# A change to a kernel

A Trainium2 kernel in raw Bass. Each change is traced through the code before it is run; then its result is given, and at the end why.

## The inputs

From the reference program:

~~~python
D_MODEL = 1024
BATCH = 1
SEQ = 256
DEPTH = 1
HEAD_DIM = 64
N_HEADS_DSA = 8
N_HEADS_MOBA = 8
N_IDX_HEADS = 4
IDX_DIM = 64
DSA_TOPK = 256
MOBA_BLOCK = 256
MOBA_TOPK = 3
N_BUCKETS = 32
MAX_DISTANCE = 128
D_FF = 2816
Q_BLOCK = 128
MOBA_Q_CHUNK = 32
EPS = 1e-6
W_DSA = N_HEADS_DSA * HEAD_DIM
W_MOBA = N_HEADS_MOBA * HEAD_DIM
W_IDX_Q = N_IDX_HEADS * IDX_DIM
SPLIT_SIZES = (W_DSA, W_DSA, W_DSA, W_MOBA, W_MOBA, W_MOBA, W_IDX_Q, IDX_DIM, N_IDX_HEADS, 2 * D_MODEL)
SPLIT_POINTS = tuple(int(v) for v in np.cumsum(SPLIT_SIZES)[:-1])
D_IN = int(sum(SPLIT_SIZES))
DEPTH_2 = 2
N_MIXERS = 2
N_MLA_LAYERS = (DEPTH_2 + 1) // 2
N_SB_LAYERS = DEPTH_2 // 2
BLOCK_Q = 128
MLA_HEADS = 8
MLA_Q_LORA = 384
MLA_KV_LORA = 256
MLA_NOPE = 128
MLA_ROPE = 64
MLA_V = 128
ROPE_THETA = 10000.0
POS_OFFSET_MAX = 4096
SB_HEADS = 8
SB_HEAD_DIM = D_MODEL // SB_HEADS
MEM_LEN = 256
MEM_HEADS = 4
MEM_HEAD_DIM = 128
D_FF_2 = 4 * D_MODEL
NEG_BIG = -1e30
_drawn_inputs = setup_inputs
def setup_inputs(seed=0):
    out = dict(first_inputs(seed))
    for name, value in second_inputs(seed + 1).items():
        if name != "x":
            out[name + "_2"] = value
    return out
def setup_inputs(seed=0):
    import zlib
    import numpy as np
    out = dict(_drawn_inputs(seed))
    spreads = {}
    factors = {'ffn1_norm': 3.446,
     'mix_norm': 3.247,
     'b_gate': 6.108,
     'q_norm_dsa': 8.0,
     'k_norm_dsa': 8.0,
     'q_norm_moba': 8.0,
     'k_norm_moba': 8.0,
     'ffn2_norm': 6.235,
     'rel_bias': 3.632,
     'norm_mix_2': 4.822,
     'norm_cross_2': 8.0,
     'norm_mem_2': 8.0,
     'norm_final_2': 7.877,
     'mla_g_q_2': 8.0,
     'mla_g_kv_2': 8.0,
     'norm_mlp_2': 8.0}
    for name, (base, spread) in spreads.items():
        noise = np.random.default_rng([zlib.crc32(name.encode()), seed]).standard_normal(out[name].shape)
        drawn = base * np.exp(spread * noise) if base else spread * noise
        out[name] = __import__('jax').numpy.asarray(drawn.astype(out[name].dtype))
    for name, factor in factors.items():
        out[name] = (out[name] * factor).astype(out[name].dtype)
    return out
~~~

## The kernel

This version passes the check below. Parts that the changes do not touch are left out, as marked.

~~~python
from contextlib import ExitStack
import numpy as np
import concourse.bass as bass
from concourse import mybir
F32 = mybir.dt.float32
F32R = mybir.dt.float32r
I32 = mybir.dt.int32
ALU = mybir.AluOpType
ACT = mybir.ActivationFunctionType
AX = mybir.AxisListType
P = 128
S = 256
NT = S // P
D = 1024
KC = D // P
TW = 512
NB = D // TW
RING = 4
# ... lines 19 to 32 left out
NORMS = ["ffn1", "mix", "ffn2", "mla", "mem0", "cross0", "mlp0", "sb", "mem1", "cross1", "mlp1", "final"]
NORM = {n: i for i, n in enumerate(NORMS)}
RMS_AT = {n: i + 1 for i, n in enumerate(n for n in NORMS if not n.startswith("mem"))}
# ... lines 36 to 38 left out
def weight_plan():
    plan, at = [], {}
    def add(section, array, tiles, width=TW):
        at.setdefault(section, len(plan))
        first = sum(1 for c in plan if c[0] == array)
        plan.extend((array, first + i, n, width) for i, n in enumerate(tiles))
# ... lines 45 to 67 left out
        for part in ("values", "keys"):
# ... lines 69 to 83 left out
def constants():
# ... lines 85 to 96 left out
    for x, (d, b) in enumerate(zip(dist, t5_buckets(dist))):
# ... lines 98 to 111 left out
    last = down[n - 1:].reshape(1, P, tiles // NB, NB, TW).transpose(0, 1, 3, 2, 4).reshape(1, P, tiles, TW)
# ... lines 113 to 170 left out
        self.sem, self.n = sem, 0
# ... lines 172 to 175 left out
def build(nc, dram, out):
    ctx = ExitStack()
    with ctx:
        def sb(name, shape, dt=F32):
            return ctx.enter_context(nc.sbuf_tensor(name, shape, dt))
        def sem(name):
            return ctx.enter_context(nc.semaphore(name))
        w_raw = sb("w_raw", [P, RING, 4 * TW])
        whi = sb("whi", [P, RING, 4 * TW], F32R)
        wlo = sb("wlo", [P, RING, 4 * TW], F32R)
        h = sb("h", [P, NT, D])
        xt_h = sb("xt_h", [P, KC, S], F32R)
        xt_l = sb("xt_l", [P, KC, S], F32R)
# ... lines 189 to 223 left out
        pos = sb("pos", [P, 4])
        ps = ctx.enter_context(nc.psum_tensor("ps", [P, 8, TW], F32))
# ... lines 226 to 246 left out
        xt_hi = sem("xt_hi")
# ... lines 248 to 291 left out
        def split_hi(act, n):
# ... lines 293 to 299 left out
            nc.scalar.activation(whi[:, s, 0:tiles * width], w_raw[:, s, 0:tiles * width],
                                 ACT.Copy).then_inc(w_hi, 1)
        def split_lo(dve, n):
# ... lines 303 to 305 left out
            nc.vector.tensor_tensor(wlo[:, s, 0:tiles * width], w_raw[:, s, 0:tiles * width],
                                    whi[:, s, 0:tiles * width].bitcast(F32), ALU.subtract).then_inc(w_lo, 1)
        def first_hi(act, n):
            for tile, full in ((0, tile_hi), (1, w_hi)):
# ... lines 310 to 313 left out
                cols = slice(tile * TW, (tile + 1) * TW)
                nc.scalar.activation(whi[:, n, cols], w_raw[:, n, cols], ACT.Copy).then_inc(full, 1)
        def first_lo(dve, n):
            for tile, full, done in ((0, tile_hi, tile_lo), (1, w_hi, w_lo)):
                cols = slice(tile * TW, (tile + 1) * TW)
                dve.wait_ge(full, n + 1)
                nc.vector.tensor_tensor(wlo[:, n, cols], w_raw[:, n, cols], whi[:, n, cols].bitcast(F32),
                                        ALU.subtract).then_inc(done, 1)
        def part_lo(dve, n, tiles, part):
            _, _, count, width = PLAN[n]
            cols = (slice(0, tiles * width), slice(tiles * width, count * width))[part]
            if part == 0:
                dve.wait_ge(w_hi, n + 1)
            nc.vector.tensor_tensor(wlo[:, slot_of(n), cols], w_raw[:, slot_of(n), cols],
                                    whi[:, slot_of(n), cols].bitcast(F32), ALU.subtract)\
                .then_inc((tile_lo, w_lo)[part], 1)
        def take_part(pe, n):
            pe.wait_ge(w_hi, n + 1)
            pe.wait_ge(tile_lo, in_parts[n])
        def next_hi(act, n):
            if n + RING < len(PLAN):
                split_hi(act, n + RING)
        def next_lo(dve, n):
            if n + RING < len(PLAN):
                split_lo(dve, n + RING)
        def take_chunk(pe, n):
            pe.wait_ge(w_hi, n + 1)
            pe.wait_ge(w_lo, n + 1)
        def mm3(acc, hi, lo, s, j, width, start, stop):
            c = slice(j * width, (j + 1) * width)
            nc.tensor.matmul(acc, hi, whi[:, s, c], start=start, stop=False)
            nc.tensor.matmul(acc, hi, wlo[:, s, c], start=False, stop=False)
            return nc.tensor.matmul(acc, lo, whi[:, s, c], start=False, stop=stop)
        def norm_banks(name):
            return bankT + bankD[0]
        def turned_by(name, pair):
            return 4 * sum(not n.startswith("mem") for n in NORMS[1:NORM[name]]) + pair + 1
        def source_ready(eng, name, block):
            updates = [n for n in NORMS[:NORM[name]] if not n.startswith("mem")]
            eng.wait_ge(h_ready, 4 * len(updates) - (2 if block == 0 else 0))
        def norm_tensor(pe, name, half, pairs=(0, 1)):
            for pair, bank in [(2 * half + p, norm_banks(name)[2 * half + p]) for p in pairs]:
                if pair % 2 == 0:
                    source_ready(pe, name, pair // 2)
                for j in range(2):
                    for t in range(NT):
                        k = 2 * pair + j
                        last = nc.tensor.transpose(bank[:, j * S + t * P:j * S + (t + 1) * P],
                                                   h[:, t, k * P:(k + 1) * P], ident)
                last.then_inc(xt_ps, 1)
        def norm_scalar(act, name, half):
            for pair in (2 * half, 2 * half + 1):
                pair_scalar(act, name, pair)
        def pair_scalar(act, name, pair):
            act.wait_ge(xt_ps, turned_by(name, pair))
            bank = norm_banks(name)[pair]
            for j in range(2):
                k = 2 * pair + j
                last = nc.scalar.activation(xt_h[:, k], bank[:, j * S:(j + 1) * S], ACT.Copy,
                                            scale=gain[:, 8 * NORM[name] + k:8 * NORM[name] + k + 1])
            last.then_inc(xt_hi, 1)
        def turned_source(eng, name, pair):
            if name == "ffn1":
                eng.wait_ge(x_in[pair], 16)
                return x_t, x_gain
            eng.wait_ge(mem_in, 2 * 16)
            return mem_t, gain[:, 8 * NORM[name]:8 * NORM[name] + KC]
        def laid_scalar(act, name, pair):
            src, gains = turned_source(act, name, pair)
            for k in (2 * pair, 2 * pair + 1):
                last = nc.scalar.activation(xt_h[:, k], src[:, k], ACT.Copy,
                                            scale=gains[:, k:k + 1])
            last.then_inc(xt_hi, 1)
        def laid_vector(dve, name, pair):
            src, gains = turned_source(dve, name, pair)
            dve.wait_ge(xt_hi, 4 * NORM[name] + pair + 1)
            for k in (2 * pair, 2 * pair + 1):
                last = nc.vector.scalar_tensor_tensor(
                    out=xt_l[:, k], in0=src[:, k], scalar=gains[:, k:k + 1],
                    in1=xt_h[:, k].bitcast(F32), op0=ALU.mult, op1=ALU.subtract)
            last.then_inc(xt_lo, 1)
        def x_squares_scalar(act):
            for pair in range(4):
                nc.scalar.activation(x_sq[:, 2 * pair:2 * pair + 2], x_t[:, 2 * pair:2 * pair + 2], ACT.Square,
                                     scale=D ** -0.5).then_inc(ms_ready, 1)
        def x_sums_vector(dve):
            total = score[:]
            for pair in range(1, 4):
                dve.wait_ge(ms_ready, pair + 1)
                first = x_sq[:, 0:2] if pair == 1 else total
                own(dve, dve_own, nc.vector.tensor_tensor(total, first, x_sq[:, 2 * pair:2 * pair + 2], ALU.add))
            nc.vector.tensor_tensor(total[:, 0], total[:, 0], total[:, 1], ALU.add).then_inc(x_root, 1)
        def x_root_vector(dve):
            dve.wait_ge(x_root, 2)
            rsqrt(dve, ms[:, 0:2], rs[:, 0:2], 1.0, EPS, 2, source=x_means).then_inc(rs_ready, 1)
        def x_mean_tensor(pe):
            pe.wait_ge(x_root, 1)
            for t in range(NT):
                last = nc.tensor.matmul(x_means[:, t:t + 1], score[:, 0, t * P:(t + 1) * P], one[:, 0:1],
                                        start=True, stop=True)
            last.then_inc(x_root, 1)
        def rms_scalar(act, name):
            c = 2 * NORM[name]
            source_ready(act, name, 1)
            for t in range(NT):
                last = nc.scalar.activation(lg[:, :, :].rearrange("p a n -> p (a n)"), h[:, t], ACT.Square,
                                            scale=D ** -0.5, accum_out=ms[:, c + t:c + t + 1])
                if t == 0:
                    own(act, act_own, last)
            last.then_inc(ms_ready, 1)
        def root_vector(dve, name):
            c = 2 * NORM[name]
            dve.wait_ge(ms_ready, RMS_AT[name] + 3)
            rsqrt(dve, ms[:, c:c + 2], rs[:, c:c + 2], 1.0, EPS, 2).then_inc(rs_ready, 1)
        def rsqrt(dve, x, y, scale, eps, n, parts=None, source=None):
            a = newton[:, 0:n]
            if parts:
                own(dve, dve_own, nc.vector.scalar_tensor_tensor(out=x, in0=parts[0], scalar=eps, in1=parts[1],
                                                                 op0=ALU.add, op1=ALU.add))
            else:
                own(dve, dve_own, nc.vector.tensor_scalar(x, x if source is None else source, scale, eps,
                                                          ALU.mult, ALU.add))
            own(dve, dve_own, nc.vector.tensor_scalar(a.bitcast(I32), x.bitcast(I32), 1, None,
                                                      ALU.arith_shift_right))
            own(dve, dve_own, nc.vector.tensor_scalar(y.bitcast(I32), a.bitcast(I32), -1.0, float(0x5f3759df),
                                                      ALU.mult, ALU.add))
            for step in range(3):
                own(dve, dve_own, nc.vector.scalar_tensor_tensor(out=a, in0=y, scalar=-0.5, in1=y,
                                                                 op0=ALU.mult, op1=ALU.mult))
                own(dve, dve_own, nc.vector.tensor_tensor(a, a, x, ALU.mult))
                last = nc.vector.scalar_tensor_tensor(out=y, in0=a, scalar=1.5, in1=y,
                                                      op0=ALU.add, op1=ALU.mult)
                if step < 2:
                    own(dve, dve_own, last)
            return last
        def norm_vector(dve, name, half):
            for pair in (2 * half, 2 * half + 1):
                pair_vector(dve, name, pair)
        def pair_vector(dve, name, pair):
            k0, hi, lo, bank = 4 * NORM[name], xt_h, xt_l, norm_banks(name)[pair]
            dve.wait_ge(xt_hi, k0 + pair + 1)
            for j in range(2):
                k = 2 * pair + j
                g = gain[:, 8 * NORM[name] + k:8 * NORM[name] + k + 1]
                last = nc.vector.scalar_tensor_tensor(
                    out=lo[:, k], in0=bank[:, j * S:(j + 1) * S], scalar=g,
                    in1=hi[:, k].bitcast(F32), op0=ALU.mult, op1=ALU.subtract)
            last.then_inc(xt_lo, 1)
        def xt_ready(pe, name, k):
            pe.wait_ge(xt_lo, 4 * NORM[name] + k // 2 + 1)
        def rms(name, t):
            return rs[:, 2 * NORM[name] + t:2 * NORM[name] + t + 1]
        def residual_vector(dve, full, scale, block, full0=0):
            for t in range(NT):
                dve.wait_ge(full, full0 + NT * block + t + 1)
                hb = h[:, t, block * TW:(block + 1) * TW]
                factor = scale(t) if callable(scale) else scale
                nc.vector.scalar_tensor_tensor(out=hb, in0=bankD[t][block], scalar=factor, in1=hb,
                                               op0=ALU.mult, op1=ALU.add).then_inc(h_ready, 1)
        def tail_scalar(act, chunks, following):
            for n in chunks[:-1]:
                next_hi(act, n)
            norm_scalar(act, following, 0)
            norm_scalar(act, following, 1)
            rms_scalar(act, following)
        def tail_vector(dve, chunks, following, full, scale, full0=0):
            half = len(chunks) // 2
            for n in chunks[:half - 1]:
                next_lo(dve, n)
            residual_vector(dve, full, scale, 0, full0)
            for n in chunks[half - 1:-1]:
                next_lo(dve, n)
            norm_vector(dve, following, 0)
            residual_vector(dve, full, scale, 1, full0)
            norm_vector(dve, following, 1)
            root_vector(dve, following)
        class Ffn:
            def __init__(self, name, steps, hk, gated, scale, following):
                if not gated:
                    c = 2 * NORM[name]
                    scale = lambda t: ms[:, c + t:c + t + 1]
                self.following = following
                self.name, self.steps, self.hk, self.gated, self.scale = name, steps, hk, gated, scale
                self.n0 = AT[name]
                self.tiles = (8 + 2 * hk) // 4
                self.up_full = sem(name + "_up_full")
                self.acted = sem(name + "_acted")
                self.hidden = sem(name + "_hidden")
                if gated:
                    self.hid_ps = sem(name + "_hid_ps")
                self.hid_hi = sem(name + "_hid_hi")
                self.hid_lo = sem(name + "_hid_lo")
                self.down_full = sem(name + "_down_full")
                ends[self.n0 + 3] = (self.up_full, NT)
                tail = self.n0 + 4 * steps
                ends[tail + 3] = (self.down_full, NB * NT)
                ends[tail + 1] = (self.down_full, NT)
                if not gated:
                    for i in range(1, steps):
                        ends[self.n0 + 4 * i + 1] = (self.up_full, NT * (i + 1))
            def up_bank(self, i, t):
                return (bankT[1], bankT[0])[t] if self.name == "ffn1" and i == 1 else bankA[t]
            def turn_bank(self, i, b):
                return bankD[1][0] if self.name == "ffn1" and i == 1 else bankT[b]
            def up(self, pe, i, s, pos, ks, fresh, first=False):
                if fresh and ks[0] == 2:
                    norm_tensor(pe, self.name, 1)
                if not self.gated:
                    return self.up_turned(pe, i, s, pos, ks, fresh)
                for t in range(NT):
                    if ks[0] == 0 and not fresh and not (self.name == "ffn1" and i == 1):
                        pe.wait_ge(self.hidden, i * NT + (t - 1))
                    if self.name == "ffn1" and i == 1 and ks[0] == 0 and t == 1:
                        x_mean_tensor(pe)
                        tables.tensor(pe)
                    for j, k in enumerate(ks):
                        if first and t == 0 and j == (1 if self.name == "ffn1" else 2):
                            take_chunk(pe, self.n0 + RING)
                        if fresh and t == 0 and k % 2 == 0:
                            xt_ready(pe, self.name, k)
                        last = mm3(self.up_bank(i, t), xt_h[:, k, t * P:(t + 1) * P], xt_l[:, k, t * P:(t + 1) * P],
                                   s, pos + j, TW, k == 0, k == KC - 1)
                    if ks[-1] == KC - 1:
                        last.then_inc(self.up_full, 1)
                return last
            def first_tensor(self, pe, c):
                n = self.n0 + c
                if c == 3:
                    take_chunk(pe, n)
                    xt_ready(pe, self.name, 6)
                    for t in range(NT):
                        for j, k in enumerate((6, 7)):
                            last = mm3(bankA[t], xt_h[:, k, t * P:(t + 1) * P], xt_l[:, k, t * P:(t + 1) * P],
                                       n, j, TW, False, k == KC - 1)
                        last.then_inc(self.up_full, 1)
                    used(last, n)
                    return
                for j, k in enumerate((2 * c, 2 * c + 1)):
                    cols = slice(j * TW, (j + 1) * TW)
                    by_tile = j == 0
                    pe.wait_ge(*((tile_hi, c + 1) if by_tile else (w_hi, n + 1)))
                    pe.wait_ge(xt_hi, c + 1)
                    for t in range(NT):
                        nc.tensor.matmul(bankA[t], xt_h[:, k, t * P:(t + 1) * P], whi[:, n, cols],
                                         start=k == 0, stop=False)
                    pe.wait_ge(xt_lo, c + 1)
                    for t in range(NT):
                        nc.tensor.matmul(bankA[t], xt_l[:, k, t * P:(t + 1) * P], whi[:, n, cols],
                                         start=False, stop=False)
                    pe.wait_ge(*((tile_lo, c + 1) if by_tile else (w_lo, n + 1)))
                    for t in range(NT):
                        last = nc.tensor.matmul(bankA[t], xt_h[:, k, t * P:(t + 1) * P], wlo[:, n, cols],
                                                start=False, stop=False)
                used(last, n)
            def up_turned(self, pe, i, s, pos, ks, fresh):
                for part in range(4):
                    b = part // 2
                    if ks[0] == 0 and not fresh and part % 2 == 0:
                        pe.wait_ge(self.acted, i * NT + (b - 1))
                    acc = ps[:, part, 0:S]
                    if fresh and ks[0] == 0:
                        xt_ready(pe, self.name, 2 * (part // 3))
                    for j, k in enumerate(ks):
                        if fresh and part == 0 and k % 2 == 0:
                            xt_ready(pe, self.name, k)
                        c = slice((pos + j) * TW + part * P, (pos + j) * TW + (part + 1) * P)
                        nc.tensor.matmul(acc, whi[:, s, c], xt_h[:, k], start=k == 0, stop=False)
                        nc.tensor.matmul(acc, wlo[:, s, c], xt_h[:, k], start=False, stop=False)
                        last = nc.tensor.matmul(acc, whi[:, s, c], xt_l[:, k], start=False, stop=k == KC - 1)
                    if ks[-1] == KC - 1 and part % 2:
                        last.then_inc(self.up_full, 1)
                return last
            def hidden_at(self, i):
                return self.hk * (i % 2)
            def down(self, pe, i, s, pos, js, final):
                for a, j in enumerate(js):
                    k, block = (j % self.hk, j // self.hk) if final else (j // NB, j % NB)
                    at = self.hidden_at(i) + k
                    for t in range(NT):
                        last = mm3(bankD[t][block], ot_h[:, at, t * P:(t + 1) * P],
                                   ot_l[:, at, t * P:(t + 1) * P], s, pos + a, TW,
                                   i == 0 and k == 0,
                                   k == self.hk - 1 and (final or self.ends_early(i, t, block)))
                        if final and k == self.hk - 1:
                            last.then_inc(self.down_full, 1)
                return last
            def ends_early(self, i, t, block):
                return not self.following and i == self.steps - 2 and t == NT - 1 and block == 1
            def turn(self, pe, i):
                pe.wait_ge(self.hidden, i * NT)
                if i > 1:
                    pe.wait_ge(self.hid_lo, i - 1)
                for k in range(self.hk):
                    for t in range(NT):
                        at = (k % 2) * S + t * P
                        last = nc.tensor.transpose(self.turn_bank(i, k // 2)[:, at:at + P],
                                                   nat[:, 0, t, k * P:(k + 1) * P], ident)
                last.then_inc(self.hid_ps, 1)
            def step_tensor(self, pe, i, n):
                for c in range(4):
                    if i == 1 and c == (2 if self.name == "ffn1" else 1) and self.gated:
                        if self.name == "ffn1":
                            pe.wait_ge(ident_in, 16)
                        self.turn(pe, 1)
                    first = n + c in in_parts
                    if first:
                        take_part(pe, n + c)
                    else:
                        take_chunk(pe, n + c)
                    tiles = list(range(c * self.tiles, (c + 1) * self.tiles))
                    ups, downs = [j for j in tiles if j < KC], [j - KC for j in tiles if j >= KC]
                    if ups:
                        last = self.up(pe, i, slot_of(n + c), 0, ups, False, first)
                    if downs:
                        if downs[0] == 0:
                            pe.wait_ge(self.hid_lo, i)
                        if c == 3 and self.gated:
                            self.down(pe, i - 1, slot_of(n + c), 0, downs[:1], False)
                            self.turn(pe, i + 1)
                            last = self.down(pe, i - 1, slot_of(n + c), 1, downs[1:], False)
                        else:
                            last = self.down(pe, i - 1, slot_of(n + c), len(ups), downs, False)
                    used(last, n + c)
            def last_halves(self, pe, n, each):
                t, half = NT - 1, TW // 2
                for part in range(2):
                    acc = bankA[part][:, 0:half]
                    for k in range(self.hk):
# ... lines 642 to 644 left out
                        nc.tensor.matmul(acc, hi, whi[:, s, c:c + half], start=k == 0, stop=False)
                        nc.tensor.matmul(acc, hi, wlo[:, s, c:c + half], start=False, stop=False)
                        last = nc.tensor.matmul(acc, lo, whi[:, s, c:c + half], start=False,
# ... lines 648 to 666 left out
            def second_half(self, pe):
                for t in range(NT):
                    for c in (2, 3):
# ... lines 670 to 672 left out
                        for j, k in enumerate((2 * c, 2 * c + 1)):
                            if t == 0 and j == 0:
                                xt_ready(pe, self.name, k)
                            last = mm3(bankA[t], xt_h[:, k, t * P:(t + 1) * P], xt_l[:, k, t * P:(t + 1) * P],
# ... lines 677 to 681 left out
            def tensor(self, pe):
                for c in range(4):
# ... lines 684 to 686 left out
                    if self.name == "ffn1":
                        self.first_tensor(pe, c)
                        continue
# ... lines 690 to 740 left out
            def scalar(self, act):
# ... lines 742 to 773 left out
                for half, n in enumerate(chunks[:2]):
# ... lines 775 to 825 left out
            def vector(self, dve):
# ... lines 827 to 837 left out
                if not self.gated:
                    at = slice(2 * NORM[self.name], 2 * NORM[self.name] + NT)
# ... lines 840 to 874 left out
                else:
                    for half, n in enumerate(chunks[:2]):
# ... lines 877 to 885 left out
            def sync(self, sp):
                n = self.n0
                for c in range(4):
                    if self.name != "ffn1" or c:
                        load_chunk(sp, n + c)
                    if self.name == "ffn1" and c < 3:
                        cols = slice(KC + (2 * c + 2) * S, KC + (2 * c + 4) * S)
# ... lines 893 to 899 left out
        class Unit:
            def __init__(self, kind, ks, width, chunks, to=None, gains=None, scale=1.0, rows=None, base=0, vals=v,
                         odd=None):
                self.vals = vals
                self.kind, self.ks, self.width, self.chunks = kind, ks, width, chunks
                self.to, self.gains, self.scale, self.rows, self.base = to, gains, scale, rows, base
                self.odd = odd
        class Project:
            def __init__(self, name, section, units, stat_h, stat_l, norm=None, need=(), scaled=None,
# ... lines 909 to 931 left out
                for u, unit in enumerate(units):
                    unit.u, unit.n = u, []
                    k = unit.ks[0]
# ... lines 935 to 953 left out
            def multiply(self, pe, unit, before=None):
                for c, (n, ks) in enumerate(unit.n):
# ... lines 956 to 959 left out
                    for part in (ks[:2], ks[2:]) if self.norm and unit.u == 0 else (ks,):
# ... lines 961 to 964 left out
                        for t in range(NT):
                            if part and part[0] == unit.ks[0] and unit.u > 0 and unit.kind != "dkv":
                                pe.wait_ge(self.evac, NT * (unit.u - 1) + t + 1)
                            if part and part[0] == unit.ks[0] and unit.u == 0 and self.before:
                                pe.wait_ge(self.before.evac, NT * (len(self.before.units) - 2) + t + 1)
                            for k in part:
                                if self.norm and unit.u == 0 and t == 0 and k % 2 == 0:
                                    xt_ready(pe, self.norm, k)
                                last = mm3(self.bank_of(unit, t)[:, 0:unit.width], self.stat_h[:, k, t * P:(t + 1) * P],
                                           self.stat_l[:, k, t * P:(t + 1) * P], slot_of(n), k - ks[0],
                                           unit.width, k == unit.ks[0], k == unit.ks[-1])
                                if k == unit.ks[-1]:
# ... lines 977 to 983 left out
            def turn_tile(self, pe, unit, t):
# ... lines 985 to 999 left out
                for c, b in enumerate(blocks):
# ... lines 1001 to 1061 left out
            def take(self, act, unit):
                if unit.to is qt and unit.kind == "qk":
                    act.wait_ge(tables.out, 16)
                for t in range(NT):
                    act.wait_ge(self.turned, NT * unit.turn + t + 1)
                    bank, s = bankT[t].rearrange("p (c s) -> p c s", c=4), slice(t * P, (t + 1) * P)
# ... lines 1068 to 1076 left out
                    elif unit.odd is not None:
                        for half, to in enumerate((unit.to[:, unit.base:unit.base + 4, s], unit.odd[:, :, s])):
# ... lines 1079 to 1198 left out
            def lower(self, dve, unit):
                for t in range(NT):
                    dve.wait_ge(self.taken, NT * unit.turn + t + 1)
                    s = slice(t * P, (t + 1) * P)
# ... lines 1203 to 1238 left out
        class LatentUp:
# ... lines 1240 to 1255 left out
            def pair(self, pe, n, p, k0, tiles):
                take_chunk(pe, n)
                for j in range(2):
                    for k in range(tiles):
                        at = k * TW + (2 * p + j) % 4 * P
                        cols, acc = slice(at, at + P), bankA[p % 2][:, j * S:(j + 1) * S]
                        nc.tensor.matmul(acc, whi[:, slot_of(n), cols], ot_h[:, k0 + k], start=k == 0, stop=False)
                        nc.tensor.matmul(acc, wlo[:, slot_of(n), cols], ot_h[:, k0 + k], start=False, stop=False)
                        last = nc.tensor.matmul(acc, whi[:, slot_of(n), cols], ot_l[:, k0 + k], start=False,
# ... lines 1265 to 1268 left out
            def rows(self, pe, n, bank, t, k0, tiles):
                take_chunk(pe, n)
                for k in range(tiles):
                    last = mm3(bank, ot_h[:, k0 + k, t * P:(t + 1) * P], ot_l[:, k0 + k, t * P:(t + 1) * P],
# ... lines 1273 to 1395 left out
        class Fill:
# ... lines 1397 to 1409 left out
            def tensor(self, pe, step):
                if step < 4:
                    c, t = divmod(step, NT)
                    n = self.n0 + c
                    if t == 0 and self.normed:
                        pe.wait_ge(xt_lo, 4 * NORM[self.normed] + 2 * (c + 1))
# ... lines 1416 to 1420 left out
                    for j in range(4):
                        k = 4 * c + j
                        last = mm3(self.banks[t], xt_h[:, k, t * P:(t + 1) * P], xt_l[:, k, t * P:(t + 1) * P],
# ... lines 1424 to 1466 left out
        def fill_steps(fillers, g):
            return [(f, step) for f in fillers for step, at in enumerate(f.groups) if at == g]
# ... lines 1469 to 1511 left out
        class Attend:
# ... lines 1513 to 1535 left out
            def score(self, pe, g):
                if g >= 2 and not self.bare:
                    pe.wait_ge(self.logits, g - 1)
                for head in self.groups[g]:
                    for i, (q, k) in enumerate(head["qk"]):
# ... lines 1541 to 1551 left out
            def value(self, pe, g):
# ... lines 1553 to 1555 left out
                for head in self.groups[g]:
                    for i, val in enumerate(head["v"]):
# ... lines 1558 to 1563 left out
            def tensor(self, pe):
# ... lines 1565 to 1571 left out
                for g in range(len(self.groups) + 3):
# ... lines 1573 to 1583 left out
                    for f, last in enumerate(self.last):
                        if last == g - 2 and not self.turned:
                            self.fin.turn(pe, f)
            def scalar(self, act):
# ... lines 1588 to 1590 left out
                for g in range(len(self.groups) + 4):
# ... lines 1592 to 1607 left out
                    for f, last in enumerate(self.last):
                        if last == g - (2 if self.turned else 3):
                            self.fin.take_hi(act, f)
            def exp_scalar(self, act, g):
# ... lines 1612 to 1614 left out
                for head in self.groups[g]:
                    cols = slice(head["at"], head["at"] + head["width"])
# ... lines 1617 to 1661 left out
            def vector(self, dve):
                self.log_vector(dve, 0)
                for g in range(len(self.groups) + 4):
# ... lines 1665 to 1672 left out
                    for f, last in enumerate(self.last):
# ... lines 1674 to 1702 left out
        class Gate:
# ... lines 1704 to 1708 left out
            def tensor(self, pe, step):
# ... lines 1710 to 1718 left out
                for j in range(4):
                    k = 4 * c + j
                    last = mm3(bankD[t][1], xt_h[:, k, t * P:(t + 1) * P], xt_l[:, k, t * P:(t + 1) * P],
# ... lines 1722 to 1741 left out
        class Select:
# ... lines 1743 to 1751 left out
            def tensor(self, pe, project):
                pe.wait_ge(project.taken, 2 * NT)
                for t, part, heads, keys in self.passes:
                    for j, head in enumerate(heads):
                        half = slice(64 * (head % 2), 64 * (head % 2) + 64)
# ... lines 1757 to 1760 left out
            def scalar(self, act):
                for i, (t, part, heads, keys) in enumerate(self.passes):
# ... lines 1763 to 1766 left out
            def vector(self, dve):
                for i, (t, part, heads, keys) in enumerate(self.passes):
                    dve.wait_ge(self.relus, i + 1)
                    for j, head in enumerate(heads):
# ... lines 1771 to 1949 left out
        class OutProject:
            def __init__(self, name, section, ks, stat_h, stat_l, need, residual=True, following=None,
# ... lines 1952 to 1954 left out
                self.name, self.n0, self.ks, self.need = name, AT[section], ks, need
# ... lines 1956 to 1958 left out
                self.chunks = len(ks) // 2
                ends[self.n0 + self.chunks // 2 - 1] = (out_full, self.full0 + NT)
                ends[self.n0 + self.chunks - 1] = (out_full, self.full0 + NB * NT)
            def tensor(self, pe):
                for s, value in self.need:
                    pe.wait_ge(s, value)
                for c in range(self.chunks):
                    take_chunk(pe, self.n0 + c)
                    for j in range(4):
                        i = 4 * c + j
                        block, k = i // len(self.ks), self.ks[i % len(self.ks)]
                        if i == len(self.ks):
# ... lines 1971 to 1974 left out
                        if self.following and i == 3 * len(self.ks) // 2:
# ... lines 1976 to 1978 left out
                        for t in range(NT):
                            last = mm3(bankD[t][block], self.stat_h[:, k, t * P:(t + 1) * P],
                                       self.stat_l[:, k, t * P:(t + 1) * P], slot_of(self.n0 + c), j, TW,
                                       k == self.ks[0], k == self.ks[-1])
                            if k == self.ks[-1]:
# ... lines 1984 to 2005 left out
        class Mixture:
# ... lines 2007 to 2022 left out
            def branch(self, pe, n, block, k0, tiles):
                for j in tiles:
                    for t in range(NT):
                        last = mm3(bankD[t][block], ot_h[:, k0 + j, t * P:(t + 1) * P],
                                   ot_l[:, k0 + j, t * P:(t + 1) * P], slot_of(n), j, TW, j == 0, j == 3)
                        if j == 3:
                            last.then_inc(self.full, 1)
            def turn(self, pe, block):
                pe.wait_ge(self.mixed, NT * (block + 1))
                for pair, bank in list(enumerate(bankT + bankA))[2 * block:2 * block + 2]:
# ... lines 2033 to 2038 left out
            def tensor(self, pe):
# ... lines 2040 to 2054 left out
                for c, n in enumerate(self.chunks):
                    half, block = divmod(c, NB)
                    take_chunk(pe, n)
                    for j in range(4):
# ... lines 2059 to 2067 left out
                        for t in range(NT):
                            last = mm3(bankD[t][block], xt_h[:, k, t * P:(t + 1) * P],
                                       xt_l[:, k, t * P:(t + 1) * P], slot_of(n), j, TW, k == 0, k == KC - 1)
# ... lines 2071 to 2078 left out
            def take_hi(self, act, block):
                for pair, bank in list(enumerate(bankT + bankA))[2 * block:2 * block + 2]:
                    act.wait_ge(self.ps, pair + 1)
                    nc.scalar.activation(xt_h[:, 2 * pair:2 * pair + 2],
                                         bank.rearrange("p (k s) -> p k s", k=2), ACT.Copy).then_inc(self.hi, 1)
            def take_lo(self, dve, block):
                for pair, bank in list(enumerate(bankT + bankA))[2 * block:2 * block + 2]:
                    dve.wait_ge(self.hi, pair + 1)
                    nc.vector.tensor_tensor(xt_l[:, 2 * pair:2 * pair + 2],
                                            bank.rearrange("p (k s) -> p k s", k=2),
                                            xt_h[:, 2 * pair:2 * pair + 2].bitcast(F32),
# ... lines 2090 to 2092 left out
                self.sigmoid(act, "b", 0)
                self.sigmoid(act, "b", 1)
                self.sigmoid(act, "a", 0)
                next_hi(act, self.br_b)
                self.sigmoid(act, "a", 1)
                next_hi(act, self.br_b + 1)
                next_hi(act, self.br_a)
                self.take_hi(act, 0)
                next_hi(act, self.br_a + 1)
                next_hi(act, self.chunks[0])
                self.take_hi(act, 1)
                next_hi(act, self.chunks[1])
                next_hi(act, self.chunks[2])
                norm_scalar(act, "ffn2", 0)
                next_hi(act, self.chunks[3])
                norm_scalar(act, "ffn2", 1)
            def gate_b(self, dve, block):
                for t in range(NT):
                    rows = self.gate["b"][block].home(t)
                    dve.wait_ge(self.sig["b"], NT * block + t + 1)
                    dve.wait_ge(self.full, NT * block + t + 1)
                    nc.vector.tensor_tensor(rows, rows, bankD[t][block], ALU.mult).then_inc(self.gated_b, 1)
            def mix(self, dve, block):
                for t in range(NT):
                    rows, other = self.gate["a"][block].home(t), self.gate["b"][block].home(t)
                    dve.wait_ge(self.sig["a"], NT * block + t + 1)
                    dve.wait_ge(self.full, NT * (NB + block) + t + 1)
                    own(dve, dve_own, nc.vector.tensor_tensor(rows, rows, bankD[t][block], ALU.mult))
                    nc.vector.tensor_tensor(rows, rows, other, ALU.add).then_inc(self.mixed, 1)
            def vector(self, dve):
                self.gate_b(dve, 0)
                next_lo(dve, self.br_b)
                self.gate_b(dve, 1)
                next_lo(dve, self.br_b + 1)
                self.mix(dve, 0)
                next_lo(dve, self.br_a)
                self.take_lo(dve, 0)
                self.mix(dve, 1)
                next_lo(dve, self.br_a + 1)
                next_lo(dve, self.chunks[0])
                self.take_lo(dve, 1)
                next_lo(dve, self.chunks[1])
                residual_vector(dve, self.full, 1.0, 0, 4 * NT)
                next_lo(dve, self.chunks[2])
                norm_vector(dve, "ffn2", 0)
                residual_vector(dve, self.full, 1.0, 1, 4 * NT)
                next_lo(dve, self.chunks[3])
                norm_vector(dve, "ffn2", 1)
            def sync(self, sp):
                for section, count in (("br_b", 2), ("br_a", 2), ("w_out", 4)):
                    for c in range(count):
                        load_chunk(sp, AT[section] + c)
            def gpsimd(self, pool):
                pass
        cross_q = sem("cross_q")
        cross_taken = sem("cross_taken")
        cross_out_hi = sem("cross_out_hi")
        cross_out_lo = sem("cross_out_lo")
        cross_full = sem("cross_full")
        class CrossAttention:
            def __init__(self, i, fills, groups, like=None):
                self.i, self.cross, self.mlp = i, f"cross{i}", f"mlp{i}"
                self.att = Attend(f"mem{i}", groups, [], [], turned=True, bare=True, like=like and like.att)
                self.keys_ready, self.values_ready = fills[0].ready, fills[1].ready
                self.q0, self.n0 = AT[f"xq{i}"], AT[f"xo{i}"]
                self.full0 = NB * NT * i
                ends[self.q0 + 1] = (cross_q, NXH * (i + 1))
                ends[self.n0], ends[self.n0 + 1] = (cross_full, self.full0 + NT), (cross_full, self.full0 + NB * NT)
            def q_bank(self, head):
                return (bankA + bankT[0:1] + bankD[1][0:1])[head][:, 0:S]
            def query(self, pe, heads, ks):
                for head in heads:
                    for k in ks:
                        if head == 0 and k % 2 == 0:
                            xt_ready(pe, self.cross, k)
                        cols = slice(k % 4 * TW + head * P, k % 4 * TW + (head + 1) * P)
                        n = slot_of(self.q0 + k // 4)
                        nc.tensor.matmul(self.q_bank(head), whi[:, n, cols], xt_h[:, k], start=k == 0, stop=False)
                        nc.tensor.matmul(self.q_bank(head), wlo[:, n, cols], xt_h[:, k], start=False, stop=False)
                        last = nc.tensor.matmul(self.q_bank(head), whi[:, n, cols], xt_l[:, k], start=False,
                                                stop=k == KC - 1)
                    if ks[-1] == KC - 1:
                        last.then_inc(cross_q, 1)
                return last
            def project(self, pe, t, block, ks):
                for k in ks:
                    last = mm3(bankD[t][block], ot_h[:, k, t * P:(t + 1) * P], ot_l[:, k, t * P:(t + 1) * P],
                               slot_of(self.n0 + block), k, TW, k == 0, k == 3)
                if ks[-1] == 3:
                    last.then_inc(cross_full, 1)
            def tensor(self, pe):
                att, i = self.att, self.i
                take_chunk(pe, self.q0)
                self.query(pe, [0, 1], [0, 1])
                norm_tensor(pe, self.cross, 1)
                self.query(pe, [0, 1], [2, 3])
                self.query(pe, [2], [0, 1])
                take_chunk(pe, self.q0 + 1)
                self.query(pe, [0, 1], [4, 5])
                self.query(pe, [0, 1], [6, 7])
                self.query(pe, [2], [2, 3])
                pe.wait_ge(*self.keys_ready)
                pe.wait_ge(cross_taken, NXH * i + 2)
                att.score(pe, 0)
                att.score(pe, 1)
                used(self.query(pe, [3], [0, 1, 2, 3]), self.q0)
                self.query(pe, [2], [4, 5, 6, 7])
                self.query(pe, [3], [4, 5])
                pe.wait_ge(cross_taken, NXH * i + 3)
                att.turn(pe, 0)
                self.query(pe, [3], [6, 7])
                att.turn(pe, 1)
                pe.wait_ge(*self.values_ready)
                att.value(pe, 0)
                att.value(pe, 1)
                pe.wait_ge(cross_taken, NXH * (i + 1))
                att.score(pe, 2)
                att.score(pe, 3)
# ... lines 2211 to 2317 left out
        class Memory:
            def __init__(self, attend, mixture):
# ... lines 2320 to 2322 left out
                self.c = 2 * NORM["mem0"]
# ... lines 2324 to 2351 left out
        class Tables:
# ... lines 2353 to 2363 left out
            def gpsimd(self, pool):
# ... lines 2365 to 2370 left out
                pool.dma_start(pos[:, 0:NT].bitcast(I32), dram["positions"]).then_inc(rest_in, 16)
# ... lines 2372 to 2396 left out
            def vector(self, dve):
# ... lines 2398 to 2401 left out
                own(dve, dve_own, nc.vector.tensor_copy(pos[:, 2:4], pos[:, 0:NT].bitcast(I32)))
                for t in range(NT):
                    for a in range(2):
                        last = nc.vector.tensor_scalar(
                            angle[:, (2 * a + t) * HALF:(2 * a + t + 1) * HALF],
                            const[:, C_FREQ:C_FREQ + HALF], pos[:, 2 + t:3 + t], None, ALU.mult)
                own(dve, dve_own, last)
                for a, quarter in enumerate((0.25, 0.0)):
                    part = slice(a * w // 2, (a + 1) * w // 2)
# ... lines 2411 to 2427 left out
        class Final:
            def __init__(self, mlp):
# ... lines 2430 to 2438 left out
                self.c, self.p = 2 * NORM["final"], 2 * len(NORMS) + 4
                self.gains = qt[:, 0:4].rearrange("p k s -> p (k s)")
                self.rows = out.rearrange("(t p) d -> p t d", p=P)
            def cols(self, b):
                return slice(b * TW, (b + 1) * TW)
            def pieces(self, t):
                edges = (0, TW, D) if t == 0 else (0, TW, TW + TW // 2, D)
                return [slice(a, b) for a, b in zip(edges, edges[1:])]
# ... lines 2447 to 2499 left out
            def add(self, t, cols, acc):
                hb = h[:, t, cols]
                return nc.vector.scalar_tensor_tensor(out=hb, in0=acc, scalar=self.mlp.scale(t), in1=hb,
                                                      op0=ALU.mult, op1=ALU.add)
            def residual(self, dve, t, part):
                cols = self.pieces(t)[part]
                dve.wait_ge(self.mlp.down_full, NB * t + part + 1)
                acc = bankA[part - 1][:, 0:TW // 2] if t == 1 and part else bankD[t][part]
                self.add(t, cols, acc).then_inc(h_ready, 1)
# ... lines 2509 to 2536 left out
        def moba_dsa():
            groups, fins = [], []
            for b in (1, 0):
                for t in range(NT):
                    keys, per = (t + 1) * P, 4 // (t + 1)
                    for heads in same_half(per):
                        group = []
                        for i, hd in enumerate(heads):
# ... lines 2545 to 2556 left out
        def mla_groups():
            groups, fins = [], []
            for t in range(NT):
                keys, per = (t + 1) * P, 4 // (t + 1)
                for heads in [list(range(h0, h0 + per)) for h0 in range(0, 8, per)]:
                    group = []
                    for i, hd in enumerate(heads):
                        s = slice(t * P, (t + 1) * P)
# ... lines 2565 to 2577 left out
        def mem_groups(name):
            groups = []
            for h0 in (0, 2):
                for t in range(NT):
                    groups.append([dict(
# ... lines 2583 to 2586 left out
                        for j, hd in enumerate((h0, h0 + 1))])
# ... lines 2588 to 2605 left out
        mix_in = Project("mix_in", "qkv", mix_units, xt_h, xt_l, norm="mix", select=select)
# ... lines 2607 to 2622 left out
        mla_down = Project("mla_down", "dq", latent_units, xt_h, xt_l, norm="mla", hand_on=True)
# ... lines 2624 to 2653 left out
        sb_in = Project("sb_in", "sb_qkv", sb_units, xt_h, xt_l, norm="sb", aside=(mem_norm1, 5))
# ... lines 2655 to 2669 left out
        def _(sp):
            sp.dma_start(x_lay[:, 0:KC + 2 * S], dram["x_t"][:, 0:KC + 2 * S]).then_inc(x_in[0], 16)
            for tile, landed in ((0, first_tile_in), (1, w_loaded[0])):
                cols = slice(tile * TW, (tile + 1) * TW)
# ... lines 2674 to 2726 left out
~~~

## The check

Each version is built for the chip and then run in the instruction-level simulator with its race detector on. The run must end, and the outputs must be finite and agree with the reference within bounds. A version can fail by a data race, a semaphore race, a deadlock, NaN or inf, wrong values, a read of memory that it has not written, or a refusal by the build. The simulator fills memory that was never written with NaN and refuses most reads of bytes that still belong to an earlier tile. The race detector takes semaphore waits and drains, with what follows from them, as order. Queue order serves between TensorE's matmuls and transposes, except in the row-tile case below; on another engine it does not order a compute instruction's write after an earlier compute instruction's read, whatever the distance. It also counts as data races, when nothing orders them, two engines on one PSUM bank and 32-partition quadrant, reads included; two matmuls from different row tiles of one tiling mode into one bank and quadrant; and two Pool instructions in which different Q7 cores both read or both write the same 16 partitions, the cores being counted from each operand's start partition. A wait on an engine's compute instruction covers its earlier compute instructions. Most reads of SBUF or PSUM bytes last written under another tensor's name are refused, padding included.

## Change 1, to the kernel above

~~~diff
--- before.py
+++ after.py
@@ -371,6 +371,8 @@
                 k = 2 * pair + j
                 last = nc.scalar.activation(xt_h[:, k], bank[:, j * S:(j + 1) * S], ACT.Copy,
                                             scale=gain[:, 8 * NORM[name] + k:8 * NORM[name] + k + 1])
+                if k == 0 and name in first_of:
+                    last.then_inc(mlp_first_hi, 1)
             last.then_inc(xt_hi, 1)
         def turned_source(eng, name, pair):
             if name == "ffn1":
@@ -451,9 +453,12 @@
                 pair_vector(dve, name, pair)
         def pair_vector(dve, name, pair):
             k0, hi, lo, bank = 4 * NORM[name], xt_h, xt_l, norm_banks(name)[pair]
-            dve.wait_ge(xt_hi, k0 + pair + 1)
             for j in range(2):
                 k = 2 * pair + j
+                if k == 0 and name in first_of:
+                    dve.wait_ge(mlp_first_hi, first_of[name])
+                else:
+                    dve.wait_ge(xt_hi, k0 + pair + 1)
                 g = gain[:, 8 * NORM[name] + k:8 * NORM[name] + k + 1]
                 last = nc.vector.scalar_tensor_tensor(
                     out=lo[:, k], in0=bank[:, j * S:(j + 1) * S], scalar=g,
@@ -2149,6 +2154,8 @@
         cross_out_hi = sem("cross_out_hi")
         cross_out_lo = sem("cross_out_lo")
         cross_full = sem("cross_full")
+        mlp_first_hi = sem("mlp_first_hi")
+        first_of = {"mlp0": 1, "mlp1": 2}
         class CrossAttention:
             def __init__(self, i, fills, groups, like=None):
                 self.i, self.cross, self.mlp = i, f"cross{i}", f"mlp{i}"
~~~

### Trace

1. The diff, hunk by hunk.
- Hunk 1, `pair_scalar`: for `k == 0` and `name` in `first_of`, the first activation (reads `bank[:, 0:S]`, writes `xt_h[:, 0]`) gets `.then_inc(mlp_first_hi, 1)`. The `xt_hi` increment stays on the j=1 activation.
- Hunk 2, `pair_vector`: the `xt_hi` wait moves into the j loop; for k=0 of mlp0 and mlp1 it becomes `dve.wait_ge(mlp_first_hi, first_of[name])`. Touched: `xt_h`, `xt_l`, `norm_banks(name)[0]`.
- Hunk 3: new semaphore `mlp_first_hi`, and `first_of = {"mlp0": 1, "mlp1": 2}`.

2. Names and build. `first_of` and `mlp_first_hi` are assigned in `build` after the closures are defined. They are looked up at call time, inside the engine programs; the printed one, `def _(sp)`, stands near line 2669, after the assignment near line 2157. One semaphore is added against the 256 on the core, of which some are reserved (the Trainium skill, "Trainium Kernel Development and Optimization", states the 256); the total cannot be formed, since many `sem(...)` lines are left out. Does one instruction now carry two increments? For k=0, j=0 carries `mlp_first_hi`; `last` is then rebound to the j=1 activation, which alone carries `xt_hi`. One each. No operand changes, so no new legality question arises.

3. Semaphore counts. `NORM["mlp0"] = 6`, `NORM["mlp1"] = 10`. `pair_scalar` with pair 0 is reached through `norm_scalar(act, following, 0)`; the calls for the cross-attention tail are in left-out lines. With one call per name, `mlp_first_hi` goes 0 to 1 at mlp0 and 1 to 2 at mlp1, both from ScalarE, with many waits between them. VectorE waits for 1, then 2. Each wait is met by exactly one increment, and neither increment depends on VectorE passing the new wait, so no cycle is added.

4. Unchanged names, for example "mix" (`k0 = 4`). Pair 0: waits `xt_hi >= 5` before j=0 and again before j=1. Pair 3: `xt_hi >= 8` twice. The repeated wait is already met; ordering equals the old code. The same holds for pairs 1 to 3 of mlp0 (`xt_hi >= 26, 27, 28`) and mlp1 (`42, 43, 44`).

5. mlp0, pair 0, SBUF side. VectorE j=0 reads `hi[:, 0]`, written by ScalarE j=0, whose completion raises `mlp_first_hi` to 1: ordered. It writes `xt_l[:, 0]`; earlier TensorE readers of `xt_l` precede the transposes that raise `xt_ps`, which ScalarE waits for in `act.wait_ge(xt_ps, turned_by(name, pair))`, so that order follows through the chain. VectorE j=1 waits `xt_hi >= 25` before reading `hi[:, 1]`. The transposed data in the bank is covered by the same `xt_ps` chain. All SBUF accesses stay ordered.

6. mlp0, pair 0, PSUM side. `ps` is `[P, 8, TW]` fp32: each `ps[:, b]` is 512 × 4 = 2048 bytes, one bank. `bank = norm_banks(name)[0]` is `bankT[0]`. Its definition is left out, but the printed slices `bank[:, j * S:(j + 1) * S]` span columns 0 to 511, and `norm_banks` hands one such 512-column object per pair, matching `TW = 512`; so both j halves lie in one 2 KiB bank, over all 128 partitions.
- ScalarE j=0 reads columns 0:256, increments `mlp_first_hi`.
- ScalarE j=1 reads columns 256:512, increments `xt_hi` to 25.
- VectorE j=0 reads `in0=bank[:, 0:256]` after `mlp_first_hi >= 1` only.
Is VectorE j=0 ordered against ScalarE j=1? The wait covers ScalarE's j=0 and earlier instructions, not the later j=1. ScalarE has no wait between its two activations, so it does not wait for VectorE either. Could an earlier VectorE wait cover it? In `tail_vector` the preceding steps are `residual_vector` (waits on TensorE's counter) and `next_lo`; in `tail_scalar` the matching `next_hi` calls come before `norm_scalar`, so waits on `w_hi` reach only earlier ScalarE work. The cross-attention variant of these tails is left out. The only printed wait covering ScalarE j=1 is `xt_hi >= 25`, now placed after VectorE j=0.

7. Is this a fault? The Trainium skill, "PSUM — Partial Sum Buffer", states that two engines on one bank and quadrant collide even when both read and even at disjoint columns. The check counts the same as a data race. ScalarE's read of columns 256:512 and VectorE's read of columns 0:256 share the bank in all four quadrants, with no semaphore between them. The same pair recurs at mlp1 with `mlp_first_hi >= 2` and `xt_hi >= 41`.

8. Remaining places. TensorE's `xt_ready` waits on `xt_lo`, still raised by the j=1 VectorE instruction; its values are untouched.

9. Weighing. The build should succeed, semaphore counts match, and no deadlock appears. The one fault is the unordered ScalarE and VectorE reads of `bankT[0]` at mlp0, pair 0, which rests on missing order and not on timing. The forecast is a data race by PSUM bank conflict, reported before any output is compared.

Verdict before the run: it fails with a data race (chance of passing: 4 in 100).

### Result

The version failed with a data race.

~~~text
PsumBankConflict: PSUM bank conflict (core 0): DVE READ(ps) and the earlier Activation READ(ps) both use PSUM bank 2, partitions 0-31, and nothing orders them: the earlier instruction is Activation instruction #460 and engine DVE is only synchronized with Activation instructions through #459.
Prior Instruction I-1874 : ACT Activation out=[dt.float32r@xt_h_set+256:[[2048, 128], [1, 256]]] in=[dt.float32@ps_set+1280:[[4096, 128], [1, 256]], 0, dt.float32@gain_set+49:[[109, 128], [1, 1]], 0] func=ActivationFunctionType.Copy  update:S[xt_hi]++1
Current Instruction I-3996 : DVE TensorScalarPtr wait:S[mlp_first_hi]>=1 out=[dt.float32r@xt_l_set:[[2048, 128], [1, 256]]] in=[dt.float32@ps_set+1024:[[4096, 128], [1, 256]], dt.float32@gain_set+48:[[109, 128], [1, 1]], dt.float32@xt_h_set:[[2048, 128], [1, 256]]] op0=AluOpType.mult reverse0=False op1=AluOpType.subtract reverse1=False apply_transpose=False is_tensor_scalar_addr=False is_scalar_tensor_tensor=True is_tensor_tensor_scan=False negate_second_output=False 
~~~

## Trying a fix

Steps 6 and 7 found it: offsets 1280 and 1024 are `bank[:, 256:512]` and `bank[:, 0:256]` of bank 2; `mlp_first_hi` covers Activation only through #459, while #460 reads on. ScalarE's second read has to wait for VectorE's first; counting both turns on `mlp_first_hi` needs no further semaphore.

~~~diff
--- before.py
+++ after.py
@@ -374,4 +374,5 @@
                 if k == 0 and name in first_of:
                     last.then_inc(mlp_first_hi, 1)
+                    act.wait_ge(mlp_first_hi, first_of[name] + 1)
             last.then_inc(xt_hi, 1)
         def turned_source(eng, name, pair):
@@ -464,4 +465,6 @@
                     out=lo[:, k], in0=bank[:, j * S:(j + 1) * S], scalar=g,
                     in1=hi[:, k].bitcast(F32), op0=ALU.mult, op1=ALU.subtract)
+                if k == 0 and name in first_of:
+                    last.then_inc(mlp_first_hi, 1)
             last.then_inc(xt_lo, 1)
         def xt_ready(pe, name, k):
@@ -2156,5 +2159,5 @@
         cross_full = sem("cross_full")
         mlp_first_hi = sem("mlp_first_hi")
-        first_of = {"mlp0": 1, "mlp1": 2}
+        first_of = {"mlp0": 1, "mlp1": 3}
         class CrossAttention:
             def __init__(self, i, fills, groups, like=None):
~~~

At mlp0 ScalarE raises `mlp_first_hi` to 1, VectorE waits for 1 and raises it to 2, and ScalarE waits for 2; at mlp1 the counts are 3 and 4. Each increment follows the wait before it, so the reads alternate and no semaphore race appears. The remaining risk is a deadlock if left-out VectorE work before `pair_vector` waits for ScalarE work after `pair_scalar`; the printed tails show none. Chance of passing: 88 in 100.

The patched version passed the check.

The pass confirms that the alternating reads of bank 2 are ordered at mlp0 and mlp1, and that no left-out line turns the handshake into a deadlock; the patched version was not run on a chip. The patch cures the fault and keeps VectorE's early start. It gives up the overlap of ScalarE's `k = 1` activation with VectorE's `k = 0` instruction. No other printed place uses `first_of`.

## Why change 1 failed

The rule stands in the check and in the Trainium skill, "PSUM — Partial Sum Buffer": two engines on one bank and quadrant collide, reads against reads and disjoint columns included. Before the change, `dve.wait_ge(xt_hi, k0 + pair + 1)` stood ahead of the j loop, so VectorE began on the bank only after ScalarE's j=1 read. A chip would be harmed whenever the two reads overlap: that page reports status 1004 and mostly wrong data for colliding readers.

The trace in hindsight. Steps 6 and 7 decided it, and both hold. Step 6 rested on the left-out definition of `bankT[0]`; the message settles it as one bank holding both halves, and shows that no left-out wait of the tail orders the j=1 activation before the VectorE read at mlp0.

Step 2 left the semaphore total open; the build of the failing version succeeded. Step 3 assumed one call per name in left-out lines; the failing run bears this out only as far as mlp0. The patched version waits for 1 to 4 on `mlp_first_hi` over mlp0 and mlp1, and its run ends, so the calls supply those counts. The same fault at mlp1 is likely but was not reported, since the failing run stopped at mlp0; the patched version orders both places.

To carry over. When a wait is moved to an earlier instruction of another engine's sequence that reads or writes PSUM, check whether the later instructions of that sequence touch the same bank and quadrant as the released instruction. This holds between any two of TensorE, ScalarE and VectorE. Disjoint columns and read-only access do not separate them. If the early start is to stay, the later instruction must be ordered after the released one, by a wait or a chain of waits, or the two must use different banks or quadrants.
